# A change to a kernel

A Trainium2 kernel in raw Bass. Each change is traced through the code before it is run; then its result is given, and at the end why.

## The inputs

From the reference program:

~~~python
D_MODEL = 1024
BATCH = 1
SEQ = 256
DEPTH = 2
N_EVEN = (DEPTH + 1) // 2
N_ODD = DEPTH // 2
EPS = 1e-6
LRU_WIDTH = D_MODEL // 2
LRU_BLOCKS = 8
LRU_BLOCK = LRU_WIDTH // LRU_BLOCKS
CONV_W = 4
LRU_C = 8.0
FOX_HEADS = 8
FOX_HEAD_DIM = (D_MODEL // 2) // FOX_HEADS
FOX_WIDTH = FOX_HEADS * FOX_HEAD_DIM
Q_BLOCK = 128
EVEN_SPLITS = [LRU_WIDTH, 2 * LRU_WIDTH, 2 * LRU_WIDTH + FOX_WIDTH, 2 * LRU_WIDTH + 2 * FOX_WIDTH, 2 * LRU_WIDTH + 3 * FOX_WIDTH]
EVEN_IN = 2 * LRU_WIDTH + 3 * FOX_WIDTH + FOX_HEADS
GLA_HEADS = 4
GLA_DK = (D_MODEL // 2) // GLA_HEADS
GLA_DV = D_MODEL // GLA_HEADS
GLA_RANK = 16
GLA_TAU = 16.0
GLA_CHUNK = 64
GLA_KW = GLA_HEADS * GLA_DK
GLA_VW = GLA_HEADS * GLA_DV
ODD_SPLITS = [GLA_KW, 2 * GLA_KW, 2 * GLA_KW + GLA_VW, 2 * GLA_KW + 2 * GLA_VW]
ODD_IN = 2 * GLA_KW + 2 * GLA_VW + GLA_RANK
D_FF = 2816
N_EXPERTS = 8
TOP_K = 2
D_FF_EXPERT = 3584
N_MIXERS = 4
GROUP_W = D_MODEL // N_MIXERS
HEAD_DIM = 64
FFN_RESID = 0.5
SC_WIDTH = 3
def setup_inputs(seed=0):
    out = dict(first_inputs(seed))
    for name, value in second_inputs(seed + 1).items():
        if name != "x":
            out[name + "_2"] = value
    return out
def setup_inputs(seed=0):
    import zlib
    import numpy as np
    out = dict(_drawn_inputs(seed))
    spreads = {}
    factors = {'ev_ga_b': 8.0,
     'ev_gx_b': 8.0,
     'ev_f_b': 84.68,
     'od_gate_b': 8.159,
     'rk_k_a_2': 32.498,
     'od_head_norm': 2.757}
    for name, (base, spread) in spreads.items():
        noise = np.random.default_rng([zlib.crc32(name.encode()), seed]).standard_normal(out[name].shape)
        drawn = base * np.exp(spread * noise) if base else spread * noise
        out[name] = __import__('jax').numpy.asarray(drawn.astype(out[name].dtype))
    for name, factor in factors.items():
        out[name] = (out[name] * factor).astype(out[name].dtype)
    return out
~~~

## The kernel

This version passes the check below. Parts that the changes do not touch are left out, as marked.

~~~python
import math
from contextlib import ExitStack
import concourse.bass as bass
from concourse import mybir
F32 = mybir.dt.float32
F32R = mybir.dt.float32r
ALU = mybir.AluOpType
ACT = mybir.ActivationFunctionType
AX = mybir.AxisListType
P = 128
S = 256
TT = S // P
D = 1024
KT = D // P
F_DENSE = 2816 // P
NE = 8
GW = 512
GROUPS = 3584 // GW
RING = 6
LEAD = 3
EPS = 1e-6
# ... lines 22 to 25 left out
ARENA_W = 19696
# ... lines 27 to 46 left out
def build(nc, A, out):
    ctx = ExitStack()
    with ctx:
# ... lines 50 to 80 left out
        MOE = phase("moe", groups=NE * GROUPS, w1=A["od_exp_w1"][0], w3=A["od_exp_w3"][0], w2=A["od_exp_w2"][0])
# ... lines 82 to 102 left out
        XHI, XLO = X2[:, :, 0, :], X2[:, :, 1, :]
        H = sb("h", [P, TT, D])
# ... lines 105 to 118 left out
        IOTA = sb("iota", [P, P])
        ROWS = sb("rows", [P, 3, P])
        COLS = sb("cols", [P, 3, P])
        GBC = sb("gbc", [P, 2, D])
        STAT = sb("stat", [P, 84])
        ARENA_AT = -(-nc.sbuf_base // 32) * 32
        ARENA = sb("arena", [P, ARENA_W])
        HN = ARENA[:, ARENA_W - 2 * D:].rearrange("p (t d) -> p t d", t=TT)
# ... lines 127 to 144 left out
        BANKS = ctx.enter_context(nc.psum_tensor("bank", [P, 8, 512], F32))
        BANK = [BANKS[:, i, :] for i in range(8)]
        YB = [[BANK[4 + 2 * t + h] for h in range(2)] for t in range(TT)]
        YT = [BANKS[:, 4 + 2 * t:6 + 2 * t, :].rearrange("p a b -> p (a b)") for t in range(TT)]
        TURNED, TURNED_LOW, TURNED_MID = (4, 5, 6, 7), (4, 5, 0, 1), (4, 5, 2, 3)
        DIAG = HID[:, :, 0:P]
# ... lines 151 to 159 stand in the diff
        nab_ready gexp_ready bcum_ready bexp_ready kdec_ready kstp_ready
# ... lines 161 to 171 left out
        gbc_full = [sem(f"gbc_full{i}") for i in range(2)]
# ... lines 173 to 213 left out
        def col(name, i=0):
            if name == "norm_mix0":
                return FIRST_COLS[:, i:i + 1]
            tile, r = row_at[name]
            return COLS[:, tile, r + i:r + i + 1]
# ... lines 219 to 261 left out
        GATES = c(TT, NE)
        LOGITS, TOP, EQ1, EQ2 = c(TT, NE), c(TT, NE), c(TT, NE), c(TT, NE)
        GSM = c(TT, 8)
        SDEC = c(4, 4)
        ON = ARENA[:, MOE_OVER:MOE_OVER + 2 * D].rearrange("p (t d) -> p t d", t=TT)
        MSK, POS = c(TT, NE), c(TT, NE)
        FLAG = c(8)
        FLAG_I = FLAG[0:1, 0:1].bitcast(mybir.dt.int32)
# ... lines 270 to 276 left out
        XG = [[rounded(f"xg{b}{part}", KT, 2 * P) for part in ("hi", "lo")] for b in range(2)]
        PSEL = rounded("psel", TT, NE, P)
        PSELT = rounded("pselt", NE, S)
        YEH, YEL = rounded("yeh", D), rounded("yel", D)
        HNH, HNL = ([part[:, 4 * t:4 * t + 4, :] for t in range(TT)] for part in (XHI, XLO))
# ... lines 282 to 323 left out
        G, YSQ = c(2, S), c(2, S)
# ... lines 325 to 332 left out
        def quarters(ap):
            return ap.rearrange("p (a b) -> p a b", a=4)
        block = ctx.enter_context(nc.Block())
        def order(eng, name):
            n = [0]
            def step(ins):
                n[0] += 1
                ins.then_inc(s[name], 1)
                return n[0]
            def link(ins):
                eng.wait_ge(s[name], step(ins))
            link.step = step
            return link
# ... lines 346 to 349 left out
        def _(sp):
# ... lines 351 to 363 left out
            for ph in plan:
# ... lines 365 to 386 left out
                else:
# ... lines 388 to 397 left out
                    with sp.Fori(1, F // 2) as i:
# ... lines 399 to 402 left out
                        load(b + 5, (c0 + 10) % RING, rows(w2, (2 * i) * P))
                    load(c0 + 3 * F - 1, (c0 + 3 * F - 1) % RING, rows(w2, (F - 1) * P))
# ... lines 405 to 411 stand in the diff
        N_LOADS = len(row_loads) + 16 + 1
        @block.gpsimd
        def _(pool):
            link = order(pool, "pool_order")
            def select(t, op, fill_, pattern, base, cm):
                link(nc.gpsimd.affine_select(out=t, in_=t, compare_op=op, fill=fill_, base=base, pattern=pattern,
                                             channel_multiplier=cm))
# ... lines 419 to 461 left out
            for lv in range(6):
                half = 1 << lv
# ... lines 464 to 466 left out
                for c in range(2):
                    part = view[64 * c:64 * c + 64, :, 1, :]
# ... lines 469 to 472 left out
            for i, g in enumerate(gbc_list):
                if i >= 2:
                    pool.wait_ge(s["gbc_used"], i - 1)
                pool.dma_start(GBC[:, i % 2, :], g.rearrange("(a n) -> a n", a=1).broadcast_to([P, D]))\
                    .then_inc(gbc_full[i % 2], 16)
                if i == 0:
                    pool.wait_ge(s["mixer_done"], 1)
# ... lines 480 to 487 stand in the diff
                                     (SGW[:, :, :], A["sg_w_2"][l].rearrange("h t s -> t h s")),
                                     (SGB[:, :], A["sg_b_2"][l]),
                                     (SGG[:, :], A["sg_ln_w_2"][l:l + 1, :].broadcast_to([P, 256])),
                                     (SGBB[:, :], A["sg_ln_b_2"][l:l + 1, :].broadcast_to([P, 256]))):
                        pool.dma_start(dst, src).then_inc(s["up_in_ready"], 16)
# ... lines 493 to 502 left out
            def nxt(name, by=1):
                n[name] = n.get(name, 0) + by
                return n[name]
            return nxt
        def last_chunk(ph):
            return ph["c0"] + {"out": KT, "ffn": 3 * ph.get("tiles", 0), "moe": 12 * N_GROUPS}[ph["kind"]] - 1
# ... lines 509 to 511 left out
        def _(pe):
# ... lines 513 to 593 left out
            def keep_busy(bank, n):
                for _ in range(n):
                    mm(BANK[bank][:, 0:P], IDENT[:, :], IDENT[:, :], start=True, stop=True)
# ... lines 597 to 616 left out
                down(c_ + 3 * T - 1, cs + 3 * T - 1, t_ + T - 1, (ts + T - 1) % 2, banks, stop=True)
# ... lines 618 to 623 stand in the diff
                        pe.wait_ge(s["m_hidlo"], 2 * prior)
# ... lines 625 to 635 left out
                def down(c_, slot, start=False, stop=False):
                    for j in range(4):
                        pe.wait_ge(s["lo_ready"], c_ + j + 1)
                        wh, wl = WHI[:, (slot + j) % RING, :], WLO[:, (slot + j) % RING, :]
                        for t in range(TT):
                            for a, (x, w) in enumerate(((DHIDHI, wh), (DHIDHI, wl), (DHIDLO, wh))):
                                for h in range(2):
                                    last = mm(YB[t][h][:, :], x[:, t, j * P:(j + 1) * P], w[:, h * 512:(h + 1) * 512],
                                              start=(start and j == 0 and a == 0), stop=(stop and j == 3 and a == 2),
                                              skip_group_check=True)
                        last.then_inc(s["chunk_used"], 1)
                def turn_hidden(n):
                    pe.wait_ge(s["m_hid"], 2 * n + 2)
                    for t in range(TT):
# ... lines 650 to 660 stand in the diff
                        pe.wait_ge(s["m_hidlo"], 2 * G)
                        down(m_chunk(G, 8), m_chunk(G, 8), start=(G == 1))
                    turn_hidden(G)
                with pe.Fori(1, NE) as e:
                    for g in range(GROUPS):
# ... lines 666 to 669 left out
                        turn_hidden(GROUPS * e + g)
                pe.wait_ge(s["m_hidlo"], 2 * N_GROUPS)
# ... lines 672 to 686 stand in the diff
                    mm(bank[:, :], chosen, YEH[:, hs], start=True, stop=False)
                    return mm(bank[:, :], chosen, YEL[:, hs], start=False, stop=True)
                def aux(G, half):
                    e, g = divmod(G, GROUPS)
# ... lines 691 to 696 stand in the diff
                                          PSEL[:, t, 2 * u + el, :].bitcast(F32), IDENT[:, :])
                    elif g in (1, 2):
                        pe.wait_ge(s["aux_free"], naux[0])
                        pe.wait_ge(s["yel_ready"], 2 * e)
# ... lines 701 to 707 stand in the diff
                    naux[0] += 1
                def up_half(G, half):
# ... lines 710 to 712 left out
                    wait(pe, ("m_silu", "m_hid")[half], G - 1)
                    if G and G % (2 * GROUPS) == 0 and half == 0:
                        pe.wait_ge(s["aux_free"], naux[0])
                    bank = BANK[2 * (G % 2) + half]
# ... lines 717 to 724 stand in the diff
                            kt = 2 * j + kk
# ... lines 726 to 752 left out
                def last_down(first):
                    pe.wait_ge(s["m_hidlo"], N_GROUPS)
                    for h in range(2):
                        for j in range(4):
# ... lines 757 to 763 left out
                            if h:
# ... lines 765 to 776 stand in the diff
# ... lines 777 to 793 left out
            def turn_norm():
                keep_busy(3, 10)
                pe.wait_ge(s["h_ready"], nxt("h_ready", 2) - 1)
                keep_busy(3, 5)
                pe.wait_ge(s["ssq_ready"], nxt("ssq_ready", 2) - 1)
                keep_busy(3, 4)
                turn_tiles()
# ... lines 801 to 805 left out
            def turn_sums(banks):
                nxt("ssq_ready", 2)
                h = nxt("h_ready", 2)
                pe.wait_ge(s["h_ready"], h - 1)
                for b in range(4):
                    turn_block(banks, 0, b)
                pe.wait_ge(s["half_ready"], nxt("half_ready"))
                for b in range(4):
                    if b == 2:
                        pe.wait_ge(s["h_ready"], h)
                    turn_block(banks, 1, b).then_inc(s["tp_ready"], 1)
# ... lines 817 to 1052 left out
            def router():
                for kt in range(KT):
                    pe.wait_ge(s["x_ready"], nxt("x_ready"))
                    for a, (w, x) in enumerate(((0, XHI), (1, XHI), (0, XLO))):
                        last = mm(BANK[2][0:NE, 0:S], RTP[w][:, kt, :], x[:, kt, :],
                                  start=(kt == 0 and a == 0), stop=(kt == KT - 1 and a == 2))
                last.then_inc(s["score_ready"], 1)
                pe.wait_ge(s["logit_ready"], 17)
# ... lines 1061 to 1067 stand in the diff
                mm(BANK[0][:, 0:8], UPPER[:, :], MSK[:, 0, :], start=True, stop=True)
                mm(BANK[0][:, 8:16], ONES[:, :], MSK[:, 0, :], start=True, stop=False)
                mm(BANK[0][:, 8:16], UPPER[:, :], MSK[:, 1, :], start=False, stop=True).then_inc(s["pos_mm"], 1)
            def hybrid(l, pr, ou):
# ... lines 1072 to 1301 left out
                for pos, kt in enumerate(MIX_ORDER):
# ... lines 1303 to 1323 left out
                    for t in R(TT):
                        for a, (x, w) in enumerate(((XHI, wh), (XHI, wl), (XLO, wh))):
                            for h in R(2):
                                last = mm(YB[t][h][:, :], x[:, kt, t * P:(t + 1) * P], w[:, h * 512:(h + 1) * 512],
                                          start=(pos == 0 and a == 0), stop=(pos == KT - 1 and a == 2),
                                          skip_group_check=True)
# ... lines 1330 to 1342 left out
            turn_sums(TURNED_MID)
# ... lines 1344 to 1354 stand in the diff
                moe_sparse()
# ... lines 1356 to 1367 left out
        def _(act):
            nxt = counter()
            af = nc.scalar.activation
            top = [0]
# ... lines 1372 to 1376 left out
            def ahead(c_, lead=LEAD, end=N_CHUNKS):
                while top[0] < min(c_ + lead + 1, end):
                    split_hi(top[0], top[0] % RING, words(top[0]))
                    top[0] += 1
            def load_root():
                af(SCRATCH_COL, EPS_COL, ACT.Sqrt)
            def norm():
                for t in range(TT):
                    act.wait_ge(s["h_ready"], nxt("h_ready"))
                    mean_square(t)
            def unrooted_entry(name, banks):
                act.wait_ge(s["h_ready"], nxt("h_ready"))
                mean_square(0, HN[:, 0, :])
                act.wait_ge(s["h_ready"], nxt("h_ready"))
                gain(name, banks)
                mean_square(1, HN[:, 0, :])
# ... lines 1393 to 1404 left out
            def gain(name, banks=TURNED):
                for b in range(4):
                    act.wait_ge(s["tp_ready"], nxt("tp_ready"))
                    for j in range(2):
                        kt = 2 * b + j
                        af(XHI[:, kt, :], BANK[banks[b]][:, j * S:(j + 1) * S], ACT.Copy, scale=col(name, kt))\
                            .then_inc(s["xhi_ready"], 1)
# ... lines 1412 to 1459 left out
            def moe_dense():
# ... lines 1461 to 1466 left out
                def turned(n):
                    for t in range(TT):
                        act.wait_ge(s["d_tp"], 2 * n + t + 1)
                        nc.scalar.copy(DHIDHI[:, t, :], BANK[t][:, :]).then_inc(s["m_hidhi"], 1)
                act.wait_ge(s["hnl_ready"], TT)
                for b in range(4):
                    act.wait_ge(s["m_tp"], b + 1)
                    for j in range(2):
# ... lines 1475 to 1481 stand in the diff
                        if i == 7:
# ... lines 1483 to 1499 left out
            def moe_sparse():
                naux = [0]
                def aux(G, half):
                    e, g = divmod(G, GROUPS)
                    u = 2 * (g - 1) + half
                    if g in (1, 2):
                        naux[0] += 1
                        if e == 0:
                            act.wait_ge(s["aux_mm"], naux[0])
                            nc.scalar.copy(PSELT[:, 2 * u:2 * u + 2, :],
# ... lines 1510 to 1520 stand in the diff
                def group(G, i):
                    if i == 1:
                        aux(G, 0)
                    if i == 3:
                        act.wait_ge(s["chunk_used"], m_chunk(G, 3) + 1)
                        wait(act, "m_hid", G)
# ... lines 1527 to 1531 left out
                def expert_out(e, used):
# ... lines 1533 to 1543 stand in the diff
                        ahead(m_chunk(G, i), LEAD, end)
                        group(G, i)
                    if G and G % GROUPS == 0:
                        expert_out(G // GROUPS - 1, m_chunk(G, 11) + 1)
# ... lines 1548 to 1554 stand in the diff
            def post(ph):
                for t in range(TT):
                    if t < TT - 1:
                        act.wait_ge(s["y_ready"], ph["y"])
# ... lines 1559 to 1624 left out
                def copy(v):
                    t = v % 2
                    act.wait_ge(s["probt_ready"], v + 1)
                    wait(act, "pv_ready", v - 1)
                    bank = BANK[4 + t] if v < 8 else BANK[1]
                    nc.scalar.copy(PT[:, t, 0:t + 1, :], bank[:, 0:(t + 1) * P].rearrange("p (b q) -> p b q", b=t + 1))\
                        .then_inc(s["probt_copied"], 1)
# ... lines 1632 to 1676 left out
            def odd_mixer(pr, ou):
# ... lines 1678 to 1724 left out
                def squares(t):
                    for h in range(4):
                        b = ((4, 5), (0, 1))[t][h // 2]
                        af(HN[:, t, h * 256:(h + 1) * 256], BANK[b][:, (h % 2) * 256:(h % 2 + 1) * 256], ACT.Square,
                           scale=256 ** -0.5, accum_out=STAT[:, 8 + 4 * t + h:9 + 4 * t + h]).then_inc(s["o_ssq"], 1)
# ... lines 1730 to 1749 left out
            def gain_part(name, b):
                act.wait_ge(s["tp_ready"], nxt("tp_ready"))
                for j in range(2):
# ... lines 1753 to 1765 stand in the diff
                def last_of(u):
# ... lines 1767 to 1881 left out
            act.wait_ge(s["first_ready"], 1)
# ... lines 1883 to 1885 left out
# ... lines 1886 to 1896 stand in the diff
# ... lines 1897 to 1919 left out
        def _(dve):
# ... lines 1921 to 1924 left out
            def mark(name):
                marks[0] += 1
                V_.memset(STAT[:, 63 + marks[0]:64 + marks[0]], 0.0).then_inc(s[name], 1)
# ... lines 1928 to 1931 left out
            def ahead(c_, lead=LEAD, end=N_CHUNKS):
                while top[0] < min(c_ + lead + 1, end):
                    dve.wait_ge(s["hi_ready"], top[0] + 1)
                    split_lo(top[0] % RING, words(top[0]))
                    top[0] += 1
# ... lines 1937 to 1956 left out
            def inverse_root(root, at, half, whole, between=None):
                x, y, h, c_ = (STAT[:, at + 2 * i:at + 2 * i + 1] for i in range(4))
                link(V_.reciprocal(y, root))
                link(V_.tensor_scalar(h, y, x, y, ALU.mult, ALU.mult))
                made = link.step(V_.tensor_scalar(c_, h, -half, whole, ALU.mult, ALU.add))
                if between:
                    between()
                dve.wait_ge(s["dve_order"], made)
                return y, c_
            def ffn_roots(again=False):
                for t in range(TT):
# ... lines 1968 to 1971 left out
                    if again:
                        link(V_.scalar_tensor_tensor(ROOT_D[t], y, c_, ROOT[t], ALU.mult, ALU.mult))
                        V_.tensor_copy(ROOT[t], ROOT_D[t]).then_inc(s["diag_ready"], 1)
                        V_.tensor_scalar(ROOT_D[t], ROOT_D[t], D ** -0.5, None, ALU.mult)
# ... lines 1976 to 1990 stand in the diff
                    for j in range(2):
                        kt = 2 * b + j
                        V_.scalar_tensor_tensor(XLO[:, kt, :], BANK[banks[b]][:, j * S:(j + 1) * S], col(name, kt),
                                                XHI[:, kt, :].bitcast(F32), ALU.mult, ALU.subtract)\
                            .then_inc(s["x_ready"], 1)
            def ffn(ph, m=0, T=None, n=S, begun=False):
# ... lines 1997 to 2009 left out
                    V_.tensor_tensor(GATE[:, qb, :], GATE[:, qb, :], RX, ALU.mult).then_inc(s["gate_ready"], 1)
# ... lines 2011 to 2027 left out
                V_.tensor_copy(RX, BANK[4][:, 0:S]).then_inc(s["rx_made"], 1)
# ... lines 2029 to 2045 left out
                for j in (T - 2, T - 1):
# ... lines 2047 to 2049 left out
                    split(3 * j + 4, m)
# ... lines 2051 to 2056 stand in the diff
                        dve.wait_ge(s["m_silu"], 2 * n + t + 1)
                        V_.scalar_tensor_tensor(DHID[:, t, :], DSIL[:, t, :], gate(t), BANK[2 + t][:, :], ALU.mult,
                                                ALU.mult).then_inc(s["m_hid"], 1)
                def turned(n):
                    for t in range(TT):
                        dve.wait_ge(s["m_hidhi"], 2 * n + t + 1)
# ... lines 2063 to 2073 stand in the diff
                        if i == 7:
                            hidden(G, lambda t: GATES[:, t, 0:1])
# ... lines 2076 to 2089 left out
                    ahead(m_chunk(N_GROUPS, i))
# ... lines 2091 to 2100 stand in the diff
                                                   ALU.mult, ALU.add)
                def aux(G, half):
                    e, g = divmod(G, GROUPS)
                    u = 2 * (g - 1) + half
                    if g in (1, 2):
                        naux[0] += 1
                        if e:
                            dve.wait_ge(s["aux_mm"], naux[0])
# ... lines 2109 to 2129 stand in the diff
                        dve.wait_ge(s["chunk_used"], m_chunk(G, 7) + 1)
                        V_.tensor_tensor(HIDG, SILG, BANK[2 * (G % 2) + 1][:, :], ALU.mult).then_inc(s["m_hid"], 1)
                def expert_out(e):
                    for h in range(2):
                        dve.wait_ge(s["yeh_ready"], 2 * e + h + 1)
# ... lines 2135 to 2141 stand in the diff
                        ahead(m_chunk(G, i), LEAD, end)
# ... lines 2143 to 2191 left out
                        V_.tensor_tensor(HN[:, t, hs], YB[t][h][:, :], GBC[:, gi, hs], ALU.mult)                            .then_inc(s["y_gained"], 1)
# ... lines 2193 to 2233 left out
                V_.tensor_copy(COLS[:, 0, :], BANK[6][:, 0:P]).then_inc(s["cols_ready"], 1)
# ... lines 2235 to 2239 left out
                V_.scalar_tensor_tensor(SPN[:, :], SPX[:, :], -1.0, SPX[:, :], ALU.mult, ALU.min).then_inc(s["spx_ready"], 1)
# ... lines 2241 to 2304 left out
                V_.tensor_tensor(colr("norm_final", KT), colr("norm_final", KT), colr("ffn1_pre0", KT), ALU.mult)
# ... lines 2306 to 2378 left out
                V_.tensor_copy(RX, BANK[4][:, 0:S]).then_inc(s["rx_made"], 1)
                dve.wait_ge(s["rx_made"], nxt("rx_made"))
                dve.wait_ge(s["bank_free"], q0 + 1)
                V_.tensor_tensor(LRT[:, :], LRT[:, :], RX[0:16, :], ALU.mult).then_inc(s["lrt_ready"], 1)
# ... lines 2383 to 2478 left out
            def router():
                def spread(x):
                    return x.rearrange("p (a b) -> p a b", b=1).broadcast_to([P, TT, NE])
                def choose(chosen, m):
                    link(V_.tensor_reduce(GSM[:, :, m], LOGITS, AX.X, ALU.max))
                    link(V_.tensor_tensor(TOP, LOGITS, spread(GSM[:, :, m]), ALU.is_equal))
                    link(V_.scalar_tensor_tensor(TOP, IOTA[:, 0:NE].rearrange("p (a b) -> p a b", a=1)
                                                 .broadcast_to([P, TT, NE]), -float(NE), TOP, ALU.add, ALU.mult))
                    link(V_.tensor_reduce(GSM[:, :, 6], TOP, AX.X, ALU.min))
# ... lines 2488 to 2536 stand in the diff
                R = range
# ... lines 2538 to 2802 left out
            V_.tensor_copy(FIRST_COLS, BANK[0][:, 0:KT]).then_inc(s["first_ready"], 1)
# ... lines 2804 to 2814 left out
# ... lines 2815 to 2826 stand in the diff
            gi = gains_wait()
            for t in range(TT):
                dve.wait_ge(s["ssq_ready"], nxt("ssq_ready"))
                link(V_.tensor_scalar(STAT[:, 36 + t:37 + t], STAT[:, t:t + 1], EPS, None, ALU.add))
                dve.wait_ge(s["root_of_ssq"], nxt("root_of_ssq"))
# ... lines 2832 to 2880 left out
~~~

## The check

Each version is built for the chip and then run in the instruction-level simulator with its race detector on. The run must end, and the outputs must be finite and agree with the reference within bounds. A version can fail by a data race, a semaphore race, a deadlock, NaN or inf, wrong values, a read of memory that it has not written, or a refusal by the build. The simulator fills memory that was never written with NaN and refuses most reads of bytes that still belong to an earlier tile.

## Change 1, to the kernel above

~~~diff
--- before.py
+++ after.py
@@ -151,9 +151,9 @@
         EPS_COL, SCRATCH_COL = STAT[:, 60:61], STAT[:, 61:62]
         ROOT, ROOT_D = ([STAT[:, at + t:at + t + 1] for t in range(TT)] for at in (2, 76))
         names = """hi_ready lo_ready chunk_used bank_free silu_ready hidhi_made
-        hid_ready half_ready gate_lo gate_sum gate_ready up_lo rx_mm rx_made lrt_ready hid_made h_ready y_ready ssq_ready root_of_ssq y_ssq y_gained y_mean root_of_y diag_ready tp_ready xhi_ready x_ready ident_ready first_tp first_ready consts_ready cols_tp cols_ready
+        hid_ready half_ready gate_lo gate_sum gate_ready up_lo rx_mm rx_made row_root gate_order lrt_ready hid_made h_ready y_ready ssq_ready root_of_ssq y_ssq y_gained y_mean root_of_y diag_ready tp_ready xhi_ready x_ready ident_ready first_tp first_ready consts_ready cols_tp cols_ready
         loads_done gbc_used dve_order pool_order router_ready msk_ready pos_mm flag_ready
-        hng_ready hnh_ready hnl_ready psel_ready rows_done xgh_ready xgl_ready m_silu m_hid m_tp m_hidhi m_hidlo
+        hnh_ready hnl_ready psel_ready rows_done xgh_ready xgl_ready m_silu m_hid m_tp m_hidhi m_hidlo
         aux_mm aux_free yeh_ready yel_ready last_comb d_tp
         conv_ready gates_mm sig_ready aexp_ready lru_ready evhi_ready pn_ready root_in root_ready spx_ready spe_ready small_ready cum_ready cumev_ready
         score_ready logit_ready prob_ready probt_ready probt_copied pv_ready
@@ -405,7 +405,7 @@
             sp.wait_ge(s["h_ready"], 2 * 11)
             sp.dma_start(out[0].rearrange("(t p) d -> p t d", p=P), H[:, :, :]).then_inc(s["out_done"], 16)
             sp.wait_ge(s["out_done"], 16)
-        gbc_list = [A["norm_ffn"][1], A["norm_final"]]
+        gbc_list = [A["norm_final"]]
         for l in range(2):
             gbc_list += [A["ffn1_post_g_2"][l], A["mix_post_g_2"][l], A["ffn2_post_g_2"][l]]
         FIRST_LOADS = sum(tile == 0 for tile, _ in row_at.values()) + 16 + 1
@@ -480,8 +480,8 @@
                     pool.dma_start(GW2[:, :], A["od_gate_w2"][0]).then_inc(s["router_ready"], 16)
                     pool.dma_start(RT[:, :, :], A["od_router"][0].rearrange("(k p) e -> p k e", p=P))\
                         .then_inc(s["router_ready"], 16)
-                if i in (2, 5):
-                    l = (i - 2) // 3
+                if i in (1, 4):
+                    l = (i - 1) // 3
                     pool.wait_ge(s["mixer_done"], 2 + l)
                     for dst, src in ((UPW[0:32, :], A["rk_w_up_2"][l]), (UPW[32:64, :], A["rk_a_up_2"][l]),
                                      (UPW[64:128, :], A["rk_g_up_2"][l]),
@@ -618,6 +618,24 @@
             def halves(c_):
                 return (WHI[:, c_ % RING, :].rearrange("p (k n) -> p k n", k=2),
                         WLO[:, c_ % RING, :].rearrange("p (k n) -> p k n", k=2))
+            def gather(bank, p, u, q, a, start):
+                kt, src = 2 * u + q, (HNH, HNL)[a]
+                for t in range(TT):
+                    last = mm(bank[:, q * S:(q + 1) * S], src[t][:, kt // 2, kt % 2 * P:(kt % 2 + 1) * P],
+                              PSEL[:, t, 2 * p:2 * p + 2, :].rearrange("p a b -> p (a b)"),
+                              start=(start and t == 0), stop=(a == 1 and t == TT - 1), skip_group_check=True)
+                return last
+            def first_gather():
+                pe.wait_ge(s["hnh_ready"], TT)
+                pe.wait_ge(s["psel_ready"], 1)
+                for a in range(2):
+                    if a:
+                        pe.wait_ge(s["hnl_ready"], TT)
+                    for u in range(4):
+                        for q in range(2):
+                            last = gather(BANK[4 + u], 0, u, q, a, a == 0 and q == 0)
+                        if a:
+                            last.then_inc(s["rows_done"], 1)
             def moe_dense():
                 def up(c_, slot, prior):
                     if not (isinstance(prior, int) and prior == 0):
@@ -650,11 +668,12 @@
                         for j in range(4):
                             last = tr(BANK[t][:, j * P:(j + 1) * P], DHID[:, t, j * P:(j + 1) * P], IDENT[:, :])
                         last.then_inc(s["d_tp"], 1)
+                pe.wait_ge(s["xgl_ready"], KT)
                 for t in range(TT):
                     for last in turn_t(t):
                         if t == TT - 1:
                             last.then_inc(s["m_tp"], 1)
-                pe.wait_ge(s["xgl_ready"], KT)
+                pe.wait_ge(s["xgl_ready"], 2 * KT)
                 for G in range(GROUPS):
                     up(m_chunk(G, 0), m_chunk(G, 0), G)
                     if G:
@@ -672,15 +691,6 @@
                 down(m_chunk(N_GROUPS, 0), m_chunk(N_GROUPS, 0), stop=True)
             def moe_sparse():
                 naux = [0]
-                def gather_pair(bank, p, u):
-                    src, part = (HNH, HNL)[u // 4], u % 4
-                    for q in range(2):
-                        kt = 2 * part + q
-                        for t in range(TT):
-                            last = mm(bank[:, q * S:(q + 1) * S], src[t][:, kt // 2, kt % 2 * P:(kt % 2 + 1) * P],
-                                      PSEL[:, t, 2 * p:2 * p + 2, :].rearrange("p a b -> p (a b)"),
-                                      start=(t == 0), stop=(t == TT - 1))
-                    return last
                 def combine(bank, e, t, h):
                     hs = slice(h * 512, (h + 1) * 512)
                     chosen = PSELT[:, e, t * P:(t + 1) * P]
@@ -691,6 +701,7 @@
                     u = 2 * (g - 1) + half
                     if g in (1, 2) and e == 0:
                         wait(pe, "aux_free", naux[0])
+                        pe.wait_ge(s["psel_ready"], 2)
                         for el in range(2):
                             for t in range(TT):
                                 last = tr(BANK[7][:, (2 * el + t) * P:(2 * el + t + 1) * P],
@@ -701,7 +712,8 @@
                         last = combine(BANK[7], e - 1, u // 2, u % 2)
                     elif g >= 3 and e % 2 == 1 and e < NE - 1:
                         pe.wait_ge(s["aux_free"], naux[0])
-                        last = gather_pair(BANK[7], (e + 1) // 2, u - 4)
+                        for a in range(2):
+                            last = gather(BANK[7], (e + 1) // 2, g - 3, half, a, a == 0)
                     else:
                         return
                     last.then_inc(s["aux_mm"], 1)
@@ -717,8 +729,8 @@
                     for j in range(4):
                         c_ = m_chunk(G, 4 * half + j)
                         if G == 0 and half == 0:
-                            pe.wait_ge(s["xgh_ready"], j + 1)
-                            pe.wait_ge(s["xgl_ready"], j + 1)
+                            pe.wait_ge(s["xgh_ready"], 2 * j + 2)
+                            pe.wait_ge(s["xgl_ready"], 2 * j + 2)
                         pe.wait_ge(s["lo_ready"], c_ + 1)
                         wh, wl = halves(c_)
                         for kk in range(2):
@@ -765,12 +777,6 @@
                                 last.then_inc(s["chunk_used"], 1)
                         if h == 0:
                             last.then_inc(s["rows_done"], 1)
-                pe.wait_ge(s["psel_ready"], 1)
-                pe.wait_ge(s["hnh_ready"], TT)
-                for u in range(8):
-                    if u == 4:
-                        pe.wait_ge(s["hnl_ready"], TT)
-                    gather_pair(BANK[u], 0, u).then_inc(s["rows_done"], 1)
                 for G in range(N_GROUPS):
                     up_half(G, 0)
                     if G:
@@ -1061,7 +1067,7 @@
                 for t in range(TT):
                     last = tr(BANK[3][:, t * NE:(t + 1) * NE], LOGT[:, t * P:(t + 1) * P], IDENT[0:NE, 0:NE])
                 last.then_inc(s["score_ready"], 1)
-                keep_busy(7, 8)
+                keep_busy(7, 12)
                 pe.wait_ge(s["msk_ready"], 1)
                 mm(BANK[1][:, 16:24], ONES[:, :], MSK[:, 0, :], start=True, stop=False)
                 mm(BANK[1][:, 16:24], ONES[:, :], MSK[:, 1, :], start=False, stop=True).then_inc(s["pos_mm"], 1)
@@ -1344,11 +1350,13 @@
             nxt("xhi_ready", KT)
             odd_mixer(OD_PROJ, OD_OUT)
             nxt("xhi_ready", KT)
-            nxt("half_ready")
-            turn_norm()
+            turn_sums(TURNED_LOW)
+            nxt("xhi_ready", KT)
             router()
             pe.wait_ge(s["flag_ready"], 1)
             crowded = pe.value_load(FLAG_I, min_val=0, max_val=1)
+            keep_busy(3, 10)
+            first_gather()
             with pe.If(crowded):
                 moe_dense()
             with pe.Else():
@@ -1475,7 +1483,7 @@
                         kt = 2 * b + j
                         af(XHI[:, kt, :], BANK[4 + b][:, j * S:(j + 1) * S], ACT.Copy, scale=col("norm_ffn1", kt))\
                             .then_inc(s["xgh_ready"], 1)
-                top[0] = MOE["c0"] + LEAD
+                top[0] = MOE["c0"] + RING
                 for G in range(GROUPS):
                     for i in range(12 if G else 8):
                         ahead(m_chunk(G, i))
@@ -1510,11 +1518,8 @@
                                            BANK[7][:, :].rearrange("p (e n) -> p e n", e=2)).then_inc(s["aux_free"], 1)
                     elif g >= 3 and e % 2 == 1 and e < NE - 1:
                         naux[0] += 1
-                        if u < 8:
-                            act.wait_ge(s["aux_mm"], naux[0])
-                            nc.scalar.copy(XG[((e + 1) // 2) % 2][0][:, 2 * (u - 4):2 * (u - 4) + 2, :],
-                                           BANK[7][:, :].rearrange("p (k n) -> p k n", k=2))\
-                                .then_inc(s["aux_free"], 1)
+                        act.wait_ge(s["aux_mm"], naux[0])
+                        gathered_hi(XG[((e + 1) // 2) % 2][0], BANK[7], 2 * (g - 3) + half).then_inc(s["xgh_ready"], 1)
                 def hidden_hi(G):
                     act.wait_ge(s["m_tp"], G + 1)
                     nc.scalar.copy(HIDGHI, BANK[6][:, :]).then_inc(s["m_hidhi"], 1)
@@ -1533,11 +1538,7 @@
                     act.wait_ge(s["chunk_used"], used)
                     for h in range(2):
                         nc.scalar.copy(YEH[:, h * 512:(h + 1) * 512], BANK[4 + h][:, :]).then_inc(s["yeh_ready"], 1)
-                top[0] = MOE["c0"] + LEAD
-                for u in range(4):
-                    act.wait_ge(s["rows_done"], u + 1)
-                    nc.scalar.copy(XG[0][0][:, 2 * u:2 * u + 2, :],
-                                   BANK[u][:, :].rearrange("p (k n) -> p k n", k=2)).then_inc(s["xgh_ready"], 1)
+                top[0] = MOE["c0"] + RING
                 end = MOE["c0"] + 12 * N_GROUPS + LEAD
                 for G in range(N_GROUPS):
                     for i in range(12 if G else 8):
@@ -1548,7 +1549,7 @@
                 hidden_hi(N_GROUPS - 1)
                 for i in range(3):
                     ahead(m_chunk(N_GROUPS, i), LEAD, end)
-                act.wait_ge(s["rows_done"], 9)
+                act.wait_ge(s["rows_done"], 5)
                 nc.scalar.copy(YEH[:, 0:512], BANK[4][:, :]).then_inc(s["yeh_ready"], 1)
                 act.wait_ge(s["chunk_used"], m_chunk(N_GROUPS, 3) + 1)
                 nc.scalar.copy(YEH[:, 512:1024], BANK[5][:, :]).then_inc(s["yeh_ready"], 1)
@@ -1753,13 +1754,22 @@
                     kt = 2 * b + j
                     af(XHI[:, kt, :], BANK[b][:, j * S:(j + 1) * S], ACT.Copy, scale=col(name, kt))\
                         .then_inc(s["xhi_ready"], 1)
+            def gathered_hi(dst, bank, kt):
+                return af(dst[:, kt, :], bank[:, kt % 2 * S:(kt % 2 + 1) * S], ACT.Copy, scale=col("norm_ffn1", kt))
             def router():
                 act.wait_ge(s["score_ready"], 17)
                 for t in range(TT):
-                    act.wait_ge(s["hng_ready"], t + 1)
-                    nc.scalar.copy(HNH[t], quarters(HN[:, t, :])).then_inc(s["hnh_ready"], 1)
+                    act.wait_ge(s["row_root"], t + 1)
+                    af(HNH[t], quarters(H[:, t, :]), ACT.Copy, scale=ROOT[t]).then_inc(s["hnh_ready"], 1)
+                ahead(MOE["c0"], RING - 1)
                 act.wait_ge(s["spx_ready"], 2)
                 af(GSM[:, :, 2], GSM[:, :, 1], ACT.Exp).then_inc(s["spe_ready"], 1)
+                act.wait_ge(s["flag_ready"], 1)
+                crowded = act.value_load(FLAG_I, min_val=0, max_val=1)
+                for kt in range(KT):
+                    act.wait_ge(s["rows_done"], kt // 2 + 1)
+                    gathered_hi(XG[0][0], BANK[4 + kt // 2], kt).then_inc(s["xgh_ready"], 1)
+                return crowded
             def hybrid(l, pr, ou):
                 R = range
                 c0, q0, oc = pr["c0"], pr["q0"], ou["c0"]
@@ -1886,11 +1896,8 @@
             ffn(EV_FFN)
             unrooted_entry("norm_mix1", TURNED_MID)
             odd_mixer(OD_PROJ, OD_OUT)
-            norm()
-            gain("norm_ffn1")
-            router()
-            act.wait_ge(s["flag_ready"], 1)
-            crowded = act.value_load(FLAG_I, min_val=0, max_val=1)
+            unrooted_entry("norm_ffn1", TURNED_LOW)
+            crowded = router()
             with act.If(crowded):
                 moe_dense()
             with act.Else():
@@ -1976,15 +1983,19 @@
                     else:
                         V_.tensor_tensor(ROOT[t], y, c_, ALU.mult).then_inc(s["diag_ready"], 1)
                         link(V_.tensor_scalar(ROOT_D[t], y, c_, D ** -0.5, ALU.mult, ALU.mult))
-            def norm(keep=False):
+            def row_root(t):
+                dve.wait_ge(s["ssq_ready"], nxt("ssq_ready"))
+                link(V_.tensor_scalar(STAT[:, 36 + t:37 + t], STAT[:, t:t + 1], EPS, None, ALU.add))
+                dve.wait_ge(s["root_of_ssq"], nxt("root_of_ssq"))
+                y, c_ = inverse_root(STAT[:, 34 + t:35 + t], 36 + t, 0.5, 1.5)
+                V_.tensor_tensor(ROOT[t], y, c_, ALU.mult).then_inc(s["row_root"], 1)
+            def norm():
                 for t in range(TT):
                     dve.wait_ge(s["ssq_ready"], nxt("ssq_ready"))
                     link(V_.tensor_scalar(STAT[:, 36 + t:37 + t], STAT[:, t:t + 1], EPS, None, ALU.add))
                     dve.wait_ge(s["root_of_ssq"], nxt("root_of_ssq"))
                     y, c_ = inverse_root(STAT[:, 34 + t:35 + t], 36 + t, 0.5, 1.5)
                     V_.tensor_scalar(DIAG[:, t, :], IDENT[:, :], y, c_, ALU.mult, ALU.mult).then_inc(s["diag_ready"], 1)
-                    if keep:
-                        link(V_.tensor_tensor(STAT[:, 2 + t:3 + t], y, c_, ALU.mult))
             def gain(name, banks=TURNED):
                 for b in range(4):
                     dve.wait_ge(s["xhi_ready"], nxt("xhi_ready", 2))
@@ -2051,6 +2062,28 @@
                     hidden(j, m)
                 split(3 * T + 2, m)
                 top[0] = min(cs + 3 * ph["tiles"] + LEAD, N_CHUNKS)
+            def gathered_lo(parts, bank, kt):
+                return V_.scalar_tensor_tensor(parts[1][:, kt, :], bank[:, kt % 2 * S:(kt % 2 + 1) * S],
+                                               col("norm_ffn1", kt), parts[0][:, kt, :].bitcast(F32),
+                                               ALU.mult, ALU.subtract)
+            def select(experts):
+                n = experts.stop - experts.start
+                for t in range(TT):
+                    last = V_.tensor_tensor(PSEL[:, t, experts, :],
+                                            IOTA[:, :].rearrange("p (a b) -> p a b", a=1).broadcast_to([P, n, P]),
+                                            POS[:, t, experts].rearrange("p (a b) -> p a b", b=1).broadcast_to([P, n, P]),
+                                            ALU.is_equal)
+                last.then_inc(s["psel_ready"], 1)
+            def gates():
+                link = order(dve, "gate_order")
+                dve.wait_ge(s["spe_ready"], 2)
+                link(V_.tensor_scalar(GSM[:, :, 3], GSM[:, :, 2], 1.0, None, ALU.add))
+                link(V_.reciprocal(GSM[:, :, 4], GSM[:, :, 3]))
+                link(V_.tensor_tensor(GSM[:, :, 5], GSM[:, :, 2], GSM[:, :, 4], ALU.mult))
+                for t in range(TT):
+                    link(V_.tensor_scalar(GATES[:, t, :], EQ1[:, t, :], GSM[:, t, 4:5], None, ALU.mult))
+                    link(V_.scalar_tensor_tensor(GATES[:, t, :], EQ2[:, t, :], GSM[:, t, 5:6], GATES[:, t, :],
+                                                 ALU.mult, ALU.add))
             def moe_dense():
                 def hidden(n, gate):
                     for t in range(TT):
@@ -2063,11 +2096,12 @@
                         V_.tensor_tensor(DHIDLO[:, t, :], BANK[t][:, :], DHIDHI[:, t, :].bitcast(F32), ALU.subtract)\
                             .then_inc(s["m_hidlo"], 1)
                 for kt in range(KT):
-                    dve.wait_ge(s["xgh_ready"], 2 * (kt // 2) + 2)
+                    dve.wait_ge(s["xgh_ready"], KT + 2 * (kt // 2) + 2)
                     V_.scalar_tensor_tensor(XLO[:, kt, :], BANK[4 + kt // 2][:, (kt % 2) * S:(kt % 2 + 1) * S],
                                             col("norm_ffn1", kt), XHI[:, kt, :].bitcast(F32), ALU.mult, ALU.subtract)\
                         .then_inc(s["xgl_ready"], 1)
-                top[0] = MOE["c0"] + LEAD
+                gates()
+                top[0] = MOE["c0"] + RING
                 for G in range(GROUPS):
                     for i in range(12 if G else 8):
                         ahead(m_chunk(G, i))
@@ -2091,10 +2125,6 @@
                 residual(MOE)
             def moe_sparse():
                 naux = [0]
-                for u in range(4):
-                    dve.wait_ge(s["rows_done"], u + 5)
-                    V_.tensor_copy(XG[0][1][:, 2 * u:2 * u + 2, :],
-                                   BANK[4 + u][:, :].rearrange("p (k n) -> p k n", k=2)).then_inc(s["xgl_ready"], 1)
                 def add_expert(bank, e, t, h):
                     hs = slice(h * 512, (h + 1) * 512)
                     return V_.scalar_tensor_tensor(H[:, t, hs], bank[:, :], GATES[:, t, e:e + 1], H[:, t, hs],
@@ -2109,21 +2139,24 @@
                             add_expert(BANK[7], e - 1, u // 2, u % 2).then_inc(s["aux_free"], 1)
                     elif g >= 3 and e % 2 == 1 and e < NE - 1:
                         naux[0] += 1
-                        if u >= 8:
-                            dve.wait_ge(s["aux_mm"], naux[0])
-                            V_.tensor_copy(XG[((e + 1) // 2) % 2][1][:, 2 * (u - 8):2 * (u - 8) + 2, :],
-                                           BANK[7][:, :].rearrange("p (k n) -> p k n", k=2))\
-                                .then_inc(s["aux_free"], 1)
+                        kt = 2 * (g - 3) + half
+                        dve.wait_ge(s["xgh_ready"], KT * (e + 1) // 2 + kt + 1)
+                        gathered_lo(XG[((e + 1) // 2) % 2], BANK[7], kt).then_inc(s["aux_free"], 1)
                 def hidden_lo(G):
                     dve.wait_ge(s["m_hidhi"], G + 1)
                     V_.tensor_tensor(HIDGLO, BANK[6][:, :], HIDGHI.bitcast(F32), ALU.subtract)\
                         .then_inc(s["m_hidlo"], 1)
                 def group(G, i):
-                    if i == 1:
+                    gathers = G % GROUPS >= 3
+                    if i == (2 if gathers else 1):
                         aux(G, 0)
+                    if G == 0 and i == 0:
+                        select(slice(2, NE))
+                    if G == 0 and i == 3:
+                        gates()
                     if i == 3 and G:
                         hidden_lo(G - 1)
-                    if i == 5:
+                    if i == (6 if gathers else 5):
                         aux(G, 1)
                     if i == 7:
                         dve.wait_ge(s["m_silu"], G + 1)
@@ -2135,7 +2168,7 @@
                         V_.tensor_tensor(YEL[:, h * 512:(h + 1) * 512], BANK[4 + h][:, :],
                                          YEH[:, h * 512:(h + 1) * 512].bitcast(F32), ALU.subtract)\
                             .then_inc(s["yel_ready"], 1)
-                top[0] = MOE["c0"] + LEAD
+                top[0] = MOE["c0"] + RING
                 end = MOE["c0"] + 12 * N_GROUPS + LEAD
                 for G in range(N_GROUPS):
                     for i in range(12 if G else 8):
@@ -2488,49 +2521,43 @@
                     link(V_.tensor_tensor(chosen, TOP, spread(GSM[:, :, 6]), ALU.is_equal))
                 def lo_rows(t):
                     dve.wait_ge(s["hnh_ready"], t + 1)
-                    V_.tensor_tensor(HNL[t], quarters(HN[:, t, :]), HNH[t].bitcast(F32), ALU.subtract)\
-                        .then_inc(s["hnl_ready"], 1)
+                    V_.scalar_tensor_tensor(HNL[t], quarters(H[:, t, :]), ROOT[t], HNH[t].bitcast(F32), ALU.mult,
+                                            ALU.subtract).then_inc(s["hnl_ready"], 1)
                 dve.wait_ge(s["score_ready"], 17)
                 V_.tensor_copy(LOGT[:, :], BANK[2][0:NE, 0:S]).then_inc(s["logit_ready"], 1)
+                row_root(1)
                 dve.wait_ge(s["score_ready"], 18)
                 link(V_.tensor_copy(flat_(LOGITS), BANK[3][:, 0:2 * NE]))
                 choose(EQ1, 0)
                 link(V_.scalar_tensor_tensor(LOGITS, EQ1, NEG, LOGITS, ALU.mult, ALU.add))
                 choose(EQ2, 3)
                 V_.tensor_tensor(flat_(MSK), flat_(EQ1), flat_(EQ2), ALU.add).then_inc(s["msk_ready"], 1)
-                V_.tensor_tensor(GSM[:, :, 1], GSM[:, :, 3], GSM[:, :, 0], ALU.subtract).then_inc(s["spx_ready"], 1)
+                dve.wait_ge(s["row_root"], TT)
+                link(V_.tensor_tensor(GSM[:, :, 1], GSM[:, :, 3], GSM[:, :, 0], ALU.subtract))
+                V_.tensor_tensor(GSM[:, :, 1], GSM[:, :, 1], STAT[:, 2:2 + TT], ALU.mult).then_inc(s["spx_ready"], 1)
                 dve.wait_ge(s["pos_mm"], 1)
                 link(V_.tensor_reduce(FLAG[:, 1:2], BANK[1][:, 16:24], AX.X, ALU.max))
                 V_.tensor_scalar(FLAG[:, 0:1].bitcast(mybir.dt.int32), FLAG[:, 1:2], float(P) + 0.5, None, ALU.is_gt)\
                     .then_inc(s["flag_ready"], 1)
+                lo_rows(0)
                 dve.wait_ge(s["msk_ready"], 1)
                 dve.wait_ge(s["pos_mm"], 2)
                 link(V_.tensor_tensor(flat_(POS), BANK[0][:, 0:16], flat_(MSK), ALU.mult))
                 link(V_.tensor_scalar(flat_(POS), flat_(POS), -1.0, None, ALU.add))
-                for t in range(TT):
-                    last = V_.tensor_tensor(PSEL[:, t, :, :],
-                                            IOTA[:, :].rearrange("p (a b) -> p a b", a=1).broadcast_to([P, NE, P]),
-                                            POS[:, t, :].rearrange("p (a b) -> p a b", b=1).broadcast_to([P, NE, P]),
-                                            ALU.is_equal)
-                last.then_inc(s["psel_ready"], 1)
-                for t in range(TT):
-                    lo_rows(t)
-                dve.wait_ge(s["spe_ready"], 2)
-                link(V_.tensor_scalar(GSM[:, :, 3], GSM[:, :, 2], 1.0, None, ALU.add))
-                link(V_.reciprocal(GSM[:, :, 4], GSM[:, :, 3]))
-                link(V_.tensor_tensor(GSM[:, :, 5], GSM[:, :, 2], GSM[:, :, 4], ALU.mult))
-                for t in range(TT):
-                    link(V_.tensor_scalar(GATES[:, t, :], EQ1[:, t, :], GSM[:, t, 4:5], None, ALU.mult))
-                    link(V_.scalar_tensor_tensor(GATES[:, t, :], EQ2[:, t, :], GSM[:, t, 5:6], GATES[:, t, :],
-                                                 ALU.mult, ALU.add))
+                select(slice(0, 2))
+                lo_rows(1)
+                for i in range(2):
+                    ahead(MOE["c0"] + i)
                 dve.wait_ge(s["flag_ready"], 1)
                 crowded = dve.value_load(FLAG_I, min_val=0, max_val=1)
+                for kt in range(KT):
+                    dve.wait_ge(s["xgh_ready"], kt + 1)
+                    gathered_lo(XG[0], BANK[4 + kt // 2], kt).then_inc(s["xgl_ready"], 1)
+                ahead(MOE["c0"] + 2)
                 with dve.If(crowded):
                     moe_dense()
                 with dve.Else():
                     moe_sparse()
-                ngbc[0] += 1
-                mark("gbc_used")
             def bcast(t_, n):
                 return t_.rearrange("p (a b) -> p a b", a=1).broadcast_to([P, n, t_.shape[1]])
             def hybrid(l, pr, ou):
@@ -2815,12 +2842,8 @@
             gain("norm_mix1", TURNED_MID)
             odd_mixer(OD_PROJ, OD_OUT)
             residual(OD_OUT)
-            norm(keep=True)
-            dve.wait_ge(gbc_full[0], 16)
-            for t in range(TT):
-                V_.scalar_tensor_tensor(HN[:, t, :], H[:, t, :], STAT[:, 2 + t:3 + t], GBC[:, 0, :], ALU.mult,
-                                        ALU.mult).then_inc(s["hng_ready"], 1)
-            gain("norm_ffn1")
+            row_root(0)
+            gain("norm_ffn1", TURNED_LOW)
             router()
             gain("norm_final")
             ahead(m_chunk(N_GROUPS, 3))
~~~

### Trace

1. The diff, in order.
 - Names: adds `row_root`, `gate_order`; drops `hng_ready`.
 - Pool: `gbc_list` loses its first entry; hybrid weight loads move from i = 2, 5 to i = 1, 4.
 - PE: `gather`, `first_gather` (banks 4–7, `rows_done`); dense waits `xgl_ready` 8, then 16; `aux` gathers one kt from both halves into BANK[7]; `up_half` waits 2j+2; old gather loop removed.
 - PE driver: `turn_sums(TURNED_LOW)` replaces `turn_norm`; `keep_busy` counts change.
 - Act: `gathered_hi` with column gain, HNH from H and ROOT, `ahead(MOE["c0"], RING - 1)`, tops at c0+6, `rows_done` 9 becomes 5.
 - DVE: `row_root`, `gathered_lo`, `select`, `gates`, unrooted logits, HNL from H.

2. Is the unrooted routing the same mathematics? The logits carry a positive per-token factor 1/root, so the maximum and second maximum stay. The gap is repaired by `GSM[:, :, 1] * STAT[:, 2:2 + TT]`. Both are [128, 2], after `dve.wait_ge(s["row_root"], TT)` and a linked subtract. HNH is H·root and the gain `col("norm_ffn1", kt)` now comes after the gather. Gathered block kt holds features 128·kt onward on the partitions, so that column fits.

3. Root ordering. Act waits `row_root` 1 and 2 before reading ROOT[0], ROOT[1]. `lo_rows(t)` reads ROOT[t] after `hnh_ready` t+1, which Act posts only after `row_root`. DVE's row_root(0) precedes `gain`, row_root(1) follows it. Act's `unrooted_entry` makes square 0, gain, square 1, so neither side waits on a later item. The body of `mean_square` is left out, but `norm` relied on it for both `ssq_ready` and `root_of_ssq`.

4. XHI and XLO reuse. HNH overwrites XHI after `score_ready` 17, attached to the last router matmul; matmuls complete in order. HNL overwrites XLO after DVE's own wait for 17. Both are closed.

5. Banks at the router. Turned blocks are in 4, 5, 0, 1. The router writes 2, then 3; its `pos_mm` writes into 1 and 0 come after all 8 `x_ready`, which DVE posts after its reads, themselves after Act's. BANK[7] was read by the residual, and `turn_sums` waits the second `h_ready` at b == 2. `keep_busy(3, 10)` hits BANK[3] after `flag_ready`, after DVE copied the logits. No overlap.

6. Accumulation bits in `first_gather`. For bank 4, a = 0, q = 0, t = 0 has start and clears the whole 2 KiB bank's bits; q = 1 has no start, finds clear bits and overwrites. With a = 1 every matmul adds. `rows_done` rises at a = 1 for u = 0..3, to 4. `last_down` makes 5, matching Act's `wait_ge(s["rows_done"], 5)`. In `aux`, half 1 starts anew and clears bits over half 0's columns, but those were evacuated before `aux_free`.

7. Later gathers. For e = 1, g = 3, half = 0: kt = 0, Act posts `xgh_ready` 9; DVE waits 8·2//2 + 0 + 1 = 9. A middle trip, e = 3, kt = 5: 16 + 6 = 22. The last, e = 5, kt = 7: 24 + 8 = 32. PE writes BANK[7] again only after DVE's `aux_free`, so Act and DVE take turns there.

8. Chunk lead. Act splits through c0+5 into slots last held by c0−6+3..c0−1, which OD_OUT has consumed. DVE reaches c0+4, c0+5 and c0+6 tops by `ahead(c0)`, `ahead(c0+1)`, `ahead(c0+2)`. Both tops are c0+RING. Act makes those high parts before waiting `spx_ready`, so DVE's `hi_ready` waits are met.

9. Selection and gates. `select(slice(0, 2))` gives `psel_ready` 1; the select of 2..7 at G = 0 gives 2, awaited by PE before the G = 1 transposes. PE meanwhile reads only experts 0 and 1. `gates` runs at G = 0, i = 3, before any `add_expert`; each branch counts `gate_order` from 0 and only one branch runs.

10. The first evacuation of banks 4–7. Act: `act.wait_ge(s["rows_done"], kt // 2 + 1)`, then `gathered_hi(XG[0][0], BANK[4 + kt // 2], kt)`, posting `xgh_ready` per kt. DVE: `dve.wait_ge(s["xgh_ready"], kt + 1)`, then `gathered_lo` from the same bank. Trip kt = 0: Act reads BANK[4] columns 0–255 and posts 1. Act's kt = 1 needs `rows_done` 1, already there, so it starts at once on BANK[4] columns 256–511. DVE's kt = 0 is released by the same 1 and reads BANK[4] columns 0–255. What orders those two? Nothing: DVE waits for 1, Act waits for nothing from DVE.

11. Do disjoint columns save it? The Trainium skill's PSUM page says two different engines on one bank and quadrant at once collide, ScalarE read with VectorE read included, even at disjoint columns. All 128 partitions are shared. The same pattern holds for kt = 2 against 3 on BANK[5], 4 against 5, 6 against 7. The neighbouring code avoids it: `gain` takes `nxt("xhi_ready", 2)` and the dense loop waits `KT + 2 * (kt // 2) + 2`, a full bank pair each time. This new wait of kt + 1 lacks that.

12. Could other waits separate them? DVE before this loop has only the `flag_ready` load behind it; Act's too. PE posts `rows_done` after the last a = 1 matmul of a bank, so both engines are typically idle and waiting. The overlap is expected on the first pair.

13. Remaining places. The removed first gain vector took a wait with it: the hybrid weight loads for l = 0 followed `gbc_used` 1 and `mixer_done` 2, and now follow only `mixer_done` 2. Whether UPW, SGW and the rest share arena bytes with the MoE is in left-out lines. Dense `turn_t` may read DIAG, no longer refreshed by `norm`; its body is left out and it matters only if an expert exceeds 128 tokens.

14. Weighing. Counts, accumulation flags and value paths close. The unordered Act and DVE reads of BANK[4] in the first evacuation are met first and need no special input. The residual doubt is whether the check counts two reads of one bank as a conflict. The possible early weight load would also be a race. The forecast is a PSUM bank conflict.

Verdict before the run: it fails with a data race (chance of passing: 36 in 100).

### Result

The version failed with a data race.

~~~text
PsumBankConflict: PSUM bank conflict (core 0): DVE READ(bank) and the earlier Activation READ(bank) both use PSUM bank 4, partitions 0-31, and nothing orders them: the earlier instruction is Activation instruction #378 and engine DVE is only synchronized with Activation instructions through #377.
Prior Instruction I-16510 : ACT Activation wait:S[rows_done]>=1 out=[dt.float32r@xg0hi_56_set+256:[[2048, 128], [1, 256]]] in=[dt.float32@bank_set+2304:[[4096, 128], [1, 256]], 0, dt.float32@cols_set+41:[[384, 128], [1, 1]], 0] func=ActivationFunctionType.Copy  update:S[xgh_ready]++1
Current Instruction I-21797 : DVE TensorScalarPtr wait:S[xgh_ready]>=1 out=[dt.float32r@xg0lo_57_set:[[2048, 128], [1, 256]]] in=[dt.float32@bank_set+2048:[[4096, 128], [1, 256]], dt.float32@cols_set+40:[[384, 128], [1, 1]], dt.float32@xg0hi_56_set:[[2048, 128], [1, 256]]] op0=AluOpType.mult reverse0=False op1=AluOpType.subtract reverse1=False apply_transpose=False is_tensor_scalar_addr=False is_scalar_tensor_tensor=True is_tensor_tensor_scan=False negate_second_output=False  update:S[xgl_ready]++1
~~~

## Trying a fix

Steps 10 and 11 found it: Activation #378 is the kt = 1 copy, released by `rows_done` 1; the DVE read is kt = 0, released by `xgh_ready` 1, hence synchronized only through #377. DVE must await both copies of each bank; later BANK[7] gathers already alternate.

~~~diff
--- before.py
+++ after.py
@@ -2552,5 +2552,5 @@
                 crowded = dve.value_load(FLAG_I, min_val=0, max_val=1)
                 for kt in range(KT):
-                    dve.wait_ge(s["xgh_ready"], kt + 1)
+                    dve.wait_ge(s["xgh_ready"], 2 * (kt // 2) + 2)
                     gathered_lo(XG[0], BANK[4 + kt // 2], kt).then_inc(s["xgl_ready"], 1)
                 ahead(MOE["c0"] + 2)
~~~

DVE now waits for 2, 4, 6, 8, so Act has left each bank before DVE enters it. Act's two copies need only `rows_done`, so no cycle arises, and the total stays 8. PE writes these banks again only after `xgl_ready`. What remains is the hybrid weight load, now held only by `mixer_done` 2, which may share bytes with the MoE in left-out lines; a pass is likelier than not. Chance of passing: 77 in 100.

The patched version passed the check.

The message names bank 4. The loop's lines repeat the pattern on banks 5–7, and the patched wait orders all four, though the patched version was not run on a chip. The wait adds only the order that the bank rule needs. It gives up DVE's start on a bank's first half while Act is still on the second; the change is kept whole. The forecast's doubt about the weight load concerned left-out lines, and the check raised nothing there.

## Why change 1 failed

The rule is that ScalarE and VectorE reads of one PSUM bank on a shared 32-partition quadrant need an order. It comes from the message and from the Trainium skill's PSUM page, which adds error 1004 and mostly wrong data for colliding reads. A chip would be harmed if the two overlap in time, which no printed wait prevents (not run on a chip).

The old kernel kept the engines apart by giving Act banks 0–3 (`BANK[u]`) and DVE banks 4–7 (`BANK[4 + u]`).

The trace in hindsight. Step 10 decided it, and step 11 supplied the rule; both hold.

The message settles step 14's doubt: READ against READ in one bank counts as a conflict. Step 12 is wrong that DVE has only the `flag_ready` load behind it: two `ahead` calls stand between `lo_rows(1)` and that load. Its idle engines were a timing guess. Neither point bears on the missing order. Step 8's claim that OD_OUT had consumed the slots rested on left-out lines, as did step 3's use of `mean_square`.

Step 13's weight load stands unchanged in the patched version, so the check found no race there on its inputs. Its dense-branch doubt stays open, because no printed line tells which branch ran.

To carry over. When ScalarE and VectorE access the same PSUM bank on a shared 32-partition quadrant, check that each access of the one is ordered before or after each access of the other, even where both only read and their columns are disjoint.
